# A change to a kernel

A Trainium2 kernel in raw Bass. Each change is traced through the code before it is run; then its result is given, and at the end why.

## The inputs

From the reference program:

~~~python
D_MODEL = 1024
BATCH = 1
SEQ = 256
DEPTH = 2
GRID_W = 64
N_MIXERS = 2
NA_HEADS = 16
NA_HEAD_DIM = D_MODEL // NA_HEADS
NA_KH = 8
NA_KW = 16
DA_HEADS = 8
DA_HEAD_DIM = D_MODEL // (2 * DA_HEADS)
Q_BLOCK = 128
T5_BUCKETS = 32
T5_MAX_DIST = 128
D_FF = 2816
CONV_WIDTH = 3
PLE_DIM = 256
N_NORMS = 5
N_A_LAYERS = (DEPTH + 1) // 2
N_B_LAYERS = DEPTH // 2
EPS = 1e-6
DEPTH_2 = 1
HG_HEADS = 4
HG_KDIM = 128
HG_VDIM = 128
HG_FDIM = HG_HEADS * HG_KDIM
HG_WIDTH = HG_HEADS * HG_VDIM
CHUNK = 64
MLA_HEADS = 4
Q_LORA = 256
KV_LORA = 128
NOPE_DIM = 128
ROPE_DIM = 64
V_DIM = 128
QK_DIM = NOPE_DIM + ROPE_DIM
MLA_WIDTH = MLA_HEADS * V_DIM
QBLOCK = 128
ROPE_THETA = 10000.0
MIX_WIDTH = HG_WIDTH + MLA_WIDTH
IN_SIZES = (HG_FDIM, HG_FDIM, HG_WIDTH, HG_WIDTH, Q_LORA, KV_LORA, ROPE_DIM)
IN_WIDTH = sum(IN_SIZES)
_drawn_inputs = setup_inputs
def setup_inputs(seed=0):
    out = dict(first_inputs(seed))
    for name, value in second_inputs(seed + 1).items():
        if name != "x":
            out[name + "_2"] = value
    return out
def setup_inputs(seed=0):
    import zlib
    import numpy as np
    out = dict(_drawn_inputs(seed))
    spreads = {}
    factors = {'ffn_conv_b': 3.507,
     'ln_ffn1_2': 8.0,
     'ln_mix_2': 6.291,
     'hg_out_norm_2': 26.36,
     'q_a_norm_2': 8.0,
     'kv_a_norm_2': 24.4,
     'ln_ffn2_2': 27.742,
     'ln_ple_2': 64.0,
     'ln_final_2': 8.238,
     'p_2': 3.441,
     'w_ple_gate_2': 5.162,
     'w_ple_proj_2': 3.444}
    for name, (base, spread) in spreads.items():
        noise = np.random.default_rng([zlib.crc32(name.encode()), seed]).standard_normal(out[name].shape)
        drawn = base * np.exp(spread * noise) if base else spread * noise
        out[name] = __import__('jax').numpy.asarray(drawn.astype(out[name].dtype))
    for name, factor in factors.items():
        out[name] = (out[name] * factor).astype(out[name].dtype)
    return out
~~~

## The kernel

This version passes the check below. Parts that the changes do not touch are left out, as marked.

~~~python
from contextlib import ExitStack
import math
import numpy as np
import concourse.bass as bass
from concourse import mybir
ALU = mybir.AluOpType
ACT = mybir.ActivationFunctionType
F32 = mybir.dt.float32
F32R = mybir.dt.float32r
I32 = mybir.dt.int32
AX = mybir.AxisListType
P = 128
S = 256
T = S // P
D = 1024
KT = D // P
BANK = 512
F = 2816
FT = F // P
FB = 256
STEPS = F // FB
EPS = 1e-6
NEG = -1e30
SLAB = 2048
RAW = 3
RING = 5
WORK = 4
NA_HEADS, NA_DIM = 16, 64
NA_ROWS, NA_W, RPB_H, RPB_W = 4, 64, 15, 31
DA_HEADS = 8
LAMBDA_INIT = 0.8 - 0.6 * math.exp(-0.3)
BUCKET_LO = [0, 1, 2, 3, 4, 5, 6, 7, 8, 12, 16, 23, 32, 46, 64, 91, S]
HG_HEADS, HG_DIM = 4, 128
HGW = HG_HEADS * HG_DIM
MLA_HEADS, NOPE, ROPE, VD = 4, 128, 64, 128
QK = NOPE + ROPE
# ... lines 37 to 42 stand in the diff
G_QA, G_SUBLN, N_VEC = 80, 83, 84
N_EARLY = 56
N_CONV = 3 * FT + FT
EARLY_UP = FT - 4
COLUMN_SLABS = {0: [0, 1, 4, 5, 8, 9, 10, 11], 3: [2, 3, 4, 5, 8, 9, 10, 11]}
VALUE_SLABS = {0: [2, 6], 3: [0, 6]}
BANK_ORDER = {0: "c0 c1 c2 c3 taps v0.0 v0.1 T0 c4 V0 T1 c5 V1 c6 c7 v1.0 v1.1 T2 V2 T3 c8 V3 c9 c10 o0 c11 c12 c13"
                 " c14 T4 c15 V4 T5 V5 T6 T7 V6 V7 o1",
              3: "v0.0 n1 v0.1 c0 c1 c2 c3 c4 c5 c6 T0 c7 V0 T1 v1.0 V1 v1.1 T2 V2 T3 c8 V3 c9 c10 o0 c11 c12 c13"
                 " c14 T4 c15 V4 T5 V5 T6 T7 V6 V7 o1"}
def plan(w):
    slabs = []
    G = {}
    H = {}
    B = {}
    count = {"g": 0, "h": 0, "used": 0, "down": 0, "acc": 0, "x": 0}
    evacuations, FREE = [0] * WORK, []
    ev = []
    E = {}
    cols = [0, 0]
    X = {}
    ACC = {}
    def stage(name, groups, steps=()):
        G[name] = count["g"]
        for i in range(groups):
            if i in steps:
                FREE.append(("split", count["h"] + max(n for n, at in enumerate(steps) if at == i) + 1))
            else:
                evacuations[count["g"] % WORK] += 1
                FREE.append(("read", evacuations[count["g"] % WORK]))
            count["g"] += 1
        count["h"] += len(steps)
# ... lines 75 to 108 left out
    for ph, kind in enumerate(PHASES):
# ... lines 110 to 116 left out
        if kind in ("na", "da"):
# ... lines 118 to 137 left out
            for i in range(12):
                if i in COLUMN_SLABS[ph]:
                    n = COLUMN_SLABS[ph].index(i)
# ... lines 141 to 147 left out
        elif kind in ("ffn", "glu"):
# ... lines 149 to 160 left out
            B[f"tiles{ph}"] = (0, FT, 2 * FT, 3 * FT)[(1, 4, 6, 8).index(ph)]
# ... lines 162 to 176 left out
        else:
# ... lines 178 to 184 left out
            norm_stage(ph, 1)
            for t in range(T):
                normalized(f"hg.{t}")
            stage("hf0", 1)
            stage("c1", 1)
            stage("hf1", 1)
            for c0, n, bank in ((4 * HGW, QLORA + KVLORA + ROPE, "c1"), (HGW, HGW, "hf1")):
                for kh in range(2):
                    n_slab(win, kh, c0, n, "used" if kh == 0 else ("bank", G[bank]))
            stage("m", 2, (0, 1) * 3)
            stage("hq0", 1)
            t_slab(win, 0, G["hq0"])
            stage("q", 4)
            add(w["w_q_up_2"][0].rearrange("(k p) n -> p k n", p=P), 2, MLA_HEADS * QK, ("bank", G["q"] + 3))
            stage("kn", 2)
            stage("vm", 2)
            add(w["w_kv_up_2"][0].rearrange("(k p) n -> p k n", p=P), 1, MLA_HEADS * (NOPE + VD),
                ("bank", G["vm"] + 1))
            stage("hq1", 1)
            t_slab(win, 256, G["hq1"])
            stage("qt", 4)
            stage("cum", 2)
            stage("kt", 2)
            stage("hi", 2)
            for kh in range(2):
                n_slab(win, kh, 2 * HGW, HGW, "used" if kh == 0 else ("bank", G["hi"] + 1))
            for kh in range(2):
                n_slab(win, kh, 3 * HGW, HGW, "used" if kh == 0 else ("gate", T))
            for u in range(MLA_HEADS):
                stage(f"T7.{u}", 1)
                if u == MLA_HEADS - 1:
# ... lines 216 to 222 stand in the diff
            stage("om", 2, (0, 1))
            B["wo7"] = len(slabs)
            acc_slabs(w["w_out_2"][0], ph)
        if kind in ("na", "da"):
            order = ("post0", "pre0", "post1", "pre1")
        else:
            order = ("post0", "post1", "pre0", "pre1") if kind == "ffn" else ("pre0", "pre1")
        for name in order:
            n = 3 if kind == "ple" and name == "pre1" else 2
            event(f"{name[:-1]}{ph if name[:4] == 'post' else ph + 1}.{name[-1]}", 1,
                  1.0 / D if kind == "ffn" and name[:4] == "post" else None, n, n)
    return slabs, G, H, B, ev, E, X, ACC, FREE, cols[0]
def two_blocks(nc, w, out):
    slabs, G, H, B, EV, E, X, ACC, FREE, n_cols = plan(w)
    n_slabs = len(slabs)
    ctx = ExitStack()
    with ctx:
        def sb(name, shape, dt=F32):
            return ctx.enter_context(nc.sbuf_tensor(name, shape, dt))
        def sem(name):
            return ctx.enter_context(nc.semaphore(name))
        acc = ctx.enter_context(nc.psum_tensor("acc", [P, 4, BANK], F32))
        work = ctx.enter_context(nc.psum_tensor("work", [P, WORK, BANK], F32))
        raw = sb("raw", [P, RAW, SLAB])
        w_hi = sb("w_hi", [P, RING, SLAB], F32R)
        w_lo = sb("w_lo", [P, RING, SLAB], F32R)
        x = sb("x", [P, T, D])
        xn = sb("xn", [P, T, D])
        pts7 = sb("pts7", [P, 2, BANK])
        hT_both = sb("hT_both", [P, KT, 2, S], F32R)
        hT_hi, hT_lo = hT_both[:, :, 0, :], hT_both[:, :, 1, :]
# ... lines 254 to 269 left out
        rinv = sb("rinv", [P, 4, 4])
        coef = sb("coef", [P, 4, 2])
        grow = sb("grow", [P, 4, T])
        lamc = sb("lamc", [P, 4])
        lame = sb("lame", [P, 2])
        subg = sb("subg", [P, 1])
        trig = sb("trig", [P, 2, T, 32])
        posi = sb("posi", [P, T], I32)
        posf = sb("posf", [P, T])
        Z = sb("Z", [P, 12800])
        def z(a, b, shape=None, parts=P):
            v = Z[0:parts, a:b]
            if shape is None:
                return v
            names = "abcd"[:len(shape)]
            return v.rearrange(f"p ({' '.join(names)}) -> p {' '.join(names)}",
                               **{n: s for n, s in zip(names[1:], shape[1:])})
        qT, kT, vtok = z(0, 2048, (KT, S)), z(2048, 4096, (KT, S)), z(4096, 6144, (T, D))
        bias = z(6144, 9216, (8, 384))
        wmask = z(12504, 12568)
        rpb, sc, pts = z(7680, 9432), z(9432, 11480, (4, BANK)), z(11480, 12504, (2, BANK))
        cbuf, glu, hid32 = z(0, 512, (2, S)), z(512, 1024, (2, S)), z(1024, 1536, (2, S))
        gsum = z(1536, 2048, (2, S))
        pp, prow = z(2048, 4096, (T, D)), z(4096, 4608, (T, 256))
        hq, lg, kin = z(0, 1024, (4, S)), z(1024, 2048, (T, HGW)), z(2048, 3072, (T, HGW))
        hk, bT, hv = z(3072, 4096, (4, S)), z(4096, 5120, (4, S)), z(5120, 6144, (T, HGW))
        lbr, lbt = z(5120, 6144, (2, HGW)), z(4608, 5120)
        qtok = z(3072, 4992, (T, 5 * QK))
        cn, qrt, rt = z(9728, 10496, (T, 384)), z(9728, 10496, (T, 6 * ROPE)), z(10496, 11776, (4, T * 5, 32))
        qn, kn, vm = z(6144, 7168, (4, S)), z(7168, 8192, (4, S)), z(8192, 9216, (T, 512))
        qr, kr = z(9216, 9728, (2, S)), gb[:, HGW:HGW + S]
# ... lines 301 to 307 stand in the diff
        invf, ang, rot, turns = z(4096, 4128), z(4128, 4256, (2, T, 32)), z(4256, 4384), z(4384, 4512)
        ebr = z(9216, 9728, None, 8)
        junk = z(10240, 12288, (4, BANK))
        rb, rb7 = z(12504, 12760), gb[:, HGW + S:HGW + 2 * S]
        tT = sb("tT", [8, 32])
        eb_dram = nc.dram_tensor("eb", (8, 512), F32, kind="Internal").ap()
        landed = [sem(f"landed{i}") for i in range(RAW)]
        hi_done, lo_done = sem("hi_done"), sem("lo_done")
        used, down_done, acc_full = sem("slab_used"), sem("down_done"), sem("acc_full")
        gate_full, gate_read, gate_ready = sem("gate_full"), sem("gate_read"), sem("gate_ready")
        bank_full = [sem(f"bank_full{i}") for i in range(WORK)]
        bank_free = [sem(f"bank_free{i}") for i in range(WORK)]
        x_loaded = [sem(f"x_loaded{i}") for i in range(T)]
        taps_loaded = sem("taps_loaded")
        first_row, rows_loaded, late_rows_loaded, ident_ready, freq_ready = sem("first_row"), sem("rows_loaded"), sem("late_rows_loaded"), sem("ident_ready"), sem("freq_ready")
        lam_loaded, lam_sum, lam_exp = sem("lam_loaded"), sem("lam_sum"), sem("lam_exp")
        pos_loaded, rot_ready, trig_ready = sem("pos_loaded"), sem("rot_ready"), sem("trig_ready")
        t5_loaded, eb_stored = sem("t5_loaded"), sem("eb_stored")
        bias_dma, consts_ready = sem("bias_dma"), sem("consts_ready")
        rpb_loaded, wmask_ready, table_ready = sem("rpb_loaded"), sem("wmask_ready"), sem("table_ready")
        gb_loaded = sem("gb_loaded")
        prow_loaded = sem("prow_loaded")
        sq_done, rstd_done = sem("sq_done"), sem("rstd_done")
        xn_ready, x_ready = sem("xn_ready"), sem("x_ready")
        part_hi, part_ready = sem("part_hi"), sem("part_ready")
        s_full, s_free, max_done = sem("s_full"), sem("s_free"), sem("max_done")
        exp_done, w_ready = sem("exp_done"), sem("w_ready")
        conv_done, act_done = sem("conv_done"), sem("act_done")
        hid_done = sem("hid_done")
        hid_hi_done, hid_ready, sig_done = sem("hid_hi_done"), sem("hid_ready"), sem("sig_done")
        rope_done = sem("rope_done")
# ... lines 339 to 341 left out
        dec_in, dec_done, qk_ready, mask_ready = sem("dec_in"), sem("dec_done"), sem("qk_ready"), sem("mask_ready")
# ... lines 343 to 351 left out
        def evacuated(eng, g):
            kind, n = FREE[g]
            if kind == "split":
                eng.wait_ge(part_ready, n)
            else:
                eng.wait_ge(bank_free[g % WORK], n)
        def open_bank(pe, g):
            if g >= WORK:
                evacuated(pe, g - WORK)
# ... lines 361 to 397 left out
        def split_done(eng, ph, t, k):
            eng.wait_ge(part_ready, H[f"n{ph}.{t}"] - 8 + split_order(ph).index(k) + 1)
# ... lines 400 to 409 left out
        def ple_index(ph):
            return (2, 5, 9).index(ph)
# ... lines 412 to 449 left out
        def _(pool):
# ... lines 451 to 464 left out
            def powers(name):
                while raised[0] <= names.index(name):
# ... lines 467 to 532 left out
            for ph in range(1, 10):
# ... lines 534 to 540 left out
                if ph == 7:
                    powers("ckv1")
                    def fall(i):
                        m = LEVELS[i]
                        bv = bT.rearrange("p a (b r) -> p (a b) r", r=2 * m)
                        dv = dec[i % 2].rearrange("p (b r) -> p b r", r=2 * m)
# ... lines 547 to 549 left out
                        pool.tensor_tensor(dv[:, :, 0:n], bv[:, :, 0:n], over(bv[:, :, m - 1], n), ALU.subtract)\
                            .then_inc(dec_in, 1)
                    for g in range(2):
                        evacuated(pool, G["cum"] + g)
                    fall(0)
                    link(pool.memset(lmask[:, :, :], 1))
                    for i, m in enumerate(LEVELS):
                        done = mask_ready if i == len(LEVELS) - 1 else None
# ... lines 558 to 567 left out
                    evacuated(pool, G["T7.3"])
                    pool.memset(A[:, 0:8, :], 0.0).then_inc(a_cleared, 1)
                    for i in range(2, len(LEVELS) - 1):
                        fall(i)
                    bv = bT.rearrange("p h (c r) -> p h c r", c=4)
                    dv = dec[1].rearrange("p (h c r) -> p h c r", h=4, c=4)
                    last = bv[:, :, :, CHUNK - 1]
                    pool.wait_ge(qk_ready, len(LEVELS) - 2)
                    pool.tensor_tensor(dv[:, :, 0:2, :], bv[:, :, 0:2, :], over(last[:, :, 0:2], CHUNK), ALU.subtract)
                    pool.tensor_copy(dv[:, :, 2, :], bv[:, :, 2, :])
                    link(pool.tensor_tensor(dv[:, :, 3, :], bv[:, :, 3, :], over(last[:, :, 2], CHUNK), ALU.add))
                    pool.tensor_tensor(dv[:, :, 0, :], dv[:, :, 0, :], over(last[:, :, 1], CHUNK), ALU.subtract)\
# ... lines 580 to 582 left out
        def _(act):
            fed = [0]
            def feed(upto):
                while fed[0] < min(upto, n_slabs):
                    n = fed[0]
                    act.wait_ge(landed[n % RAW], 16 * (n // RAW + 1))
                    if n >= RING:
                        released(act, n - RING)
                    size = slabs[n][1] * slabs[n][2]
                    act.activation(w_hi[:, n % RING, 0:size], raw[:, n % RAW, 0:size], ACT.Copy).then_inc(hi_done, 1)
                    fed[0] += 1
# ... lines 594 to 608 left out
            def tile_parts(ph, t, steps=range(8)):
                if ph < 10:
                    for i in steps:
                        if i >= 2:
                            act.wait_ge(part_ready, H[f"n{ph}.{t}"] - 8 + i - 1)
                        elif (ph, t) in ACC_TURN:
                            act.wait_ge(turn_full, 2 * ACC_TURN.index((ph, t)) + i + 1)
# ... lines 616 to 665 left out
            def scales_out(ph):
                act.wait_ge(scales_full, UNSCALED.index(ph) + 1)
# ... lines 668 to 889 left out
            def weights_turned7(u):
                if u >= 2:
                    full(act, G[f"V7.{u - 2}"])
                g = G[f"T7.{u}"]
                evac(g, pts7[:, u % 2, :].rearrange("p (a b) -> p a b", a=4), bank(g, 4))
# ... lines 895 to 951 left out
            def mixer(b):
# ... lines 953 to 973 left out
                def decay(i):
                    m = LEVELS[i]
                    act.wait_ge(dec_in, i + 1)
                    dv = dec[i % 2].rearrange("p (b h r) -> p b h r", h=2, r=m)
                    act.activation(dv[:, :, 0, :], dv[:, :, 0, :], ACT.Exp, scale=-1.0)
                    src = bT.rearrange("p a (b h r) -> p (a b) h r", h=2, r=m)[:, :, 1, :] if m == 64 else dv[:, :, 1, :]
                    act.activation(dv[:, :, 1, :], src, ACT.Exp).then_inc(dec_done, 1)
# ... lines 981 to 994 left out
                        split(aux_hi[:, i, t * P:(t + 1) * P], bank(G["m"] + t)[:, i * P:(i + 1) * P],
                              vecT[:, G_QA + i:G_QA + i + 1])
                scales_out(7)
                feed(b + 8)
                log_forget(0)
                log_forget(1)
                feed(b + 9)
                for t in range(T):
                    evac(G["q"] + 2 * t, qtok[:, t, 0:512], bank(G["q"] + 2 * t))
                    evac(G["q"] + 2 * t + 1, qtok[:, t, 512:768], bank(G["q"] + 2 * t + 1)[:, 0:256])
                for i in range(2):
                    evac(G["kn"] + i, kn[:, 2 * i:2 * i + 2, :], bank(G["kn"] + i, 2))
                for t in range(T):
                    evac(G["vm"] + t, vm[:, t, :], bank(G["vm"] + t))
                feed(b + 11)
                for t in range(T):
                    evac(G["qt"] + t, backwards(qn[:, :, t * P:(t + 1) * P]), bank(G["qt"] + t, 4))
                evac(G["qt"] + 2, backwards(qr.rearrange("p a (t c) -> p (a t) c", t=T)), bank(G["qt"] + 2, 4))
                evac(G["qt"] + 3, kr, bank(G["qt"] + 3)[:, 0:S])
                for i in range(2):
                    evac(G["cum"] + i, bT[:, 2 * i:2 * i + 2, :], bank(G["cum"] + i, 2))
                for i in range(2):
                    evac(G["kt"] + i, hk[:, 2 * i:2 * i + 2, :], bank(G["kt"] + i, 2))
                feed(b + 13)
                decay(0)
                exps7(0)
                exps7(1)
                for t in range(T):
                    full(act, G["hi"] + t)
                    act.activation(hv[:, t, :], bank(G["hi"] + t), ACT.Copy, scale=root(t))\
                        .then_inc(bank_free[(G["hi"] + t) % WORK], 1)
                weights_turned7(0)
# ... lines 1027 to 1034 stand in the diff
                decay(2)
                for t in range(T):
# ... lines 1037 to 1046 stand in the diff
                act.wait_ge(dec_in, len(LEVELS))
                dv = dec[1].rearrange("p (h c r) -> p h c r", h=4, c=4)
                act.activation(dv[:, :, 0:2, :], dv[:, :, 0:2, :], ACT.Exp, scale=-1.0)
                act.activation(dv[:, :, 2:4, :], dv[:, :, 2:4, :], ACT.Exp).then_inc(dec_done, 1)
                feed(b + 17)
                act.wait_ge(gate_read, T)
                for t in range(T):
                    act.activation(gate[:, t, :], gate[:, t, :], ACT.Silu).then_inc(gate_ready, 1)
                evac(G["cross"], A[:, 8:12, :], bank(G["cross"], 4))
                for t in range(T):
                    full(act, G["ho"] + t)
                    for h in range(HG_HEADS):
                        square_sum(xn[:, t, h * P:(h + 1) * P], bank(G["ho"] + t)[:, h * P:(h + 1) * P],
                                   E[f"hg{t}"][1] + h)
                for t in range(T):
                    full(act, G["om"] + t)
                    split(hT_hi[:, 0:4, t * P:(t + 1) * P], bank(G["om"] + t, 4))
            act.dma_start(vrow[0:KT, :], rows[0][0].rearrange("(r p) -> r p", p=P)).then_inc(first_row, 16)
            for t in range(T):
                pre(0, t)
            act.dma_start(z(11864, 12120), bass.AP(w["da_lambda"].tensor, 0, [[0, P], [1, 256]])).then_inc(lam_loaded, 16)
            with nc.allow_non_contiguous_dma(reason="256 positions and 256 table entries, once"):
                act.dma_start(posi[:, :], w["positions_2"][0].rearrange("(t p) -> p t", p=P)).then_inc(pos_loaded, 16)
                act.dma_start(tT[:, :], w["t5_table"].rearrange("b h -> h b")).then_inc(t5_loaded, 16)
            gains(w["norm_g"][0, 1], D)
            evacuated(act, G["vec"])
            tile_parts(0, 0)
            tile_parts(0, 1)
            act.wait_ge(hi_done, 1)
            fed[0] = 1
            feed(3)
            columns_out(0, 0)
# ... lines 1079 to 1108 left out
        def _(dve):
# ... lines 1110 to 1114 left out
            def feed(upto):
                while fed[0] < min(upto, n_slabs):
                    n = fed[0]
                    dve.wait_ge(hi_done, n + 1)
                    size = slabs[n][1] * slabs[n][2]
                    dve.tensor_tensor(w_lo[:, n % RING, 0:size], raw[:, n % RAW, 0:size],
                                      w_hi[:, n % RING, 0:size].bitcast(F32), ALU.subtract).then_inc(lo_done, 1)
                    fed[0] += 1
# ... lines 1123 to 1330 left out
            def scaled_outputs(ph, q):
                i, c = E[f"o{ph}.{q}"]
                dve.wait_ge(rstd_done, i + 3)
                for u in range(4 * q, 4 * q + 4):
                    evacuated(dve, G[f"V{ph}.{u}"])
# ... lines 1336 to 1434 left out
            def output7(u):
                g = G[f"V7.{u}"]
                dve.wait_ge(exp_done, exps_before(7) + 2 * (u + 1))
                link(dve.reciprocal(rinv[:, u % 4, 0:2], rsum[:, u % 4, 0:2]))
                full(dve, g)
                col = u * VD + HGW
                for a in range(2):
                    ins = dve.tensor_scalar(xn[:, 1 - a, col:col + VD], bank(g)[:, a * VD:(a + 1) * VD],
                                            rinv[:, u % 4, a:a + 1], None, ALU.mult)
                ins.then_inc(bank_free[g % WORK], 1)
# ... lines 1445 to 1457 left out
            def ffn(ph, kind):
# ... lines 1459 to 1464 left out
                for c in range(FT):
# ... lines 1466 to 1472 left out
                    evacuated(dve, g)
                    if c == 0:
                        dve.wait_ge(scales_ready, UNSCALED.index(ph) + 1)
# ... lines 1476 to 1497 left out
                    evacuated(dve, g + 1)
# ... lines 1499 to 1542 left out
            def mixer(b):
                def latents(t):
                    i, c = E[f"ckv{t}"]
                    dve.wait_ge(rstd_done, i + 1)
                    g, cq = G[f"c{t}"], E[f"cq{t}"][1]
                    r = E[f"pre7.{t}"][1]
                    dve.tensor_scalar(cn[:, t, 0:QLORA], bank(g)[:, 0:QLORA], rstd[:, cq:cq + 1], rstd[:, r:r + 1],
                                      ALU.mult, ALU.mult)
                    dve.tensor_scalar(cn[:, t, QLORA:384], bank(g)[:, QLORA:384], rstd[:, c:c + 1], rstd[:, r:r + 1],
                                      ALU.mult, ALU.mult)\
                        .then_inc(bank_free[g % WORK], 1)
                def forget(t):
                    dve.wait_ge(f_sig, t + 1)
                    link(dve.tensor_tensor(lg[:, t, :], lg[:, t, :], lbr[:, 1, :], ALU.mult))
                    link(dve.tensor_tensor(lg[:, t, :], lg[:, t, :], lbr[:, 0, :], ALU.add))
                    dve.tensor_scalar(lg[:, t, :], lg[:, t, :], 1e-19, None, ALU.max).then_inc(f_ready, 1)
                    evacuated(dve, G[f"hf{t}"])
                    dve.tensor_tensor(kin[:, t, :], kin[:, t, :], lbr[:, 1, :], ALU.mult).then_inc(kin_ready, 1)
                def rope():
                    for i in range(4):
                        evacuated(dve, G["q"] + i)
                    dve.wait_ge(trig_ready, 1)
                    heads = qtok.rearrange("p t (h c) -> p t h c", h=5)
                    turned_heads = qrt.rearrange("p t (h c) -> p t h c", h=6)
                    x1, x2 = heads[:, :, :, NOPE:NOPE + 32], heads[:, :, :, NOPE + 32:QK]
                    sin, cos = [bass.AP(trig[:, i, :, :].tensor, trig[:, i, :, :].offset,
                                        [trig[:, i, :, :].ap[0], [32, T], [0, 5], [1, 32]]) for i in range(2)]
                    tmp = [rt[:, i, :, :].rearrange("p (t h) c -> p t h c", t=T) for i in range(4)]
                    for i, (u, v) in enumerate(((x1, cos), (x2, sin), (x2, cos), (x1, sin))):
                        ins = dve.tensor_tensor(tmp[i], u, v, ALU.mult)
                    link(ins)
                    dve.tensor_tensor(turned_heads[:, :, 0:5, 0:32], tmp[0], tmp[1], ALU.subtract)
                    link(dve.tensor_tensor(turned_heads[:, :, 0:5, 32:64], tmp[2], tmp[3], ALU.add))
                    dve.tensor_copy(qrt[:, :, 5 * ROPE:6 * ROPE], qrt[:, :, 4 * ROPE:5 * ROPE]).then_inc(rope_done, 1)
# ... lines 1577 to 1583 stand in the diff
                    dve.tensor_tensor(o[:, :, 1, :], qv[:, :, 1, :], dv[:, :, 1, :], ALU.mult).then_inc(qk_ready, 1)
                def gather(i):
                    for q in range(2):
# ... lines 1587 to 1593 stand in the diff
                def query(i):
                    g = G[f"hq{i}"]
                    full(dve, g)
                    dve.wait_ge(scales_ready, UNSCALED.index(7) + 1)
                    dve.tensor_tensor(hq[:, 2 * i:2 * i + 2, :], bank(g, 2),
                                      bass.AP(rb7.tensor, rb7.offset, [rb7.ap[0], [0, 2], [1, S]]), ALU.mult)\
                        .then_inc(bank_free[g % WORK], 1)
                feed(b + 4)
                tile_parts(7, 1)
                for t in range(T):
                    i, r = E[f"pre7.{t}"]
                    dve.wait_ge(rstd_done, i + 1)
                    dve.tensor_scalar(minus_r[:, t:t + 1], rstd[:, r:r + 1], -1.0, None, ALU.mult).then_inc(minus_ready, 1)
                latents(0)
                feed(b + 5)
                forget(0)
                latents(1)
                feed(b + 7)
                for i in range(3):
                    for t in range(T):
                        tile = slice(t * P, (t + 1) * P)
                        split(aux_lo[:, i, tile], bank(G["m"] + t)[:, i * P:(i + 1) * P], aux_hi[:, i, tile],
                              H["m"] - 5 + 2 * i + t, vecT[:, G_QA + i:G_QA + i + 1])
                forget(1)
                query(0)
                feed(b + 9)
                rope()
                query(1)
                feed(b + 12)
                for i in range(2):
                    evacuated(dve, G["kt"] + i)
                for i in range(2):
                    evacuated(dve, G[f"hq{i}"])
                feed(b + 13)
                scores7(0)
                scores7(1)
                keyed(0)
                feed(b + 14)
                scores7(2)
# ... lines 1633 to 1664 stand in the diff
                def gated(t):
                    i, c = E[f"hg{t}"]
                    dve.wait_ge(rstd_done, i + 1)
                    g, v = G["ho"] + t, xn[:, t, 0:HGW]
                    dve.tensor_tensor(v.rearrange("p (h c) -> p h c", h=4), bank(g, 4),
                                      over(rstd[:, c:c + 4], P), ALU.mult).then_inc(bank_free[g % WORK], 1)
                    evacuated(dve, g)
                    link(dve.tensor_tensor(v, v, gb[:, 0:HGW], ALU.mult))
                    dve.tensor_tensor(v, v, gate[:, t, :], ALU.mult).then_inc(xn_ready, 1)
                gated(0)
                gated(1)
                for t in range(T):
                    tile = slice(t * P, (t + 1) * P)
                    split(hT_lo[:, 0:4, tile], bank(G["om"] + t, 4), hT_hi[:, 0:4, tile], H["om"] - 1 + t)
            g = G["vec"]
            full(dve, g)
            dve.tensor_copy(vecT[:, 0:KT], bank(g)[:, 0:KT]).then_inc(bank_free[g % WORK], 1)
            normed(0, 0)
            evacuated(dve, g)
            def lambdas():
                dve.wait_ge(lam_loaded, 16)
                link(dve.tensor_tensor(lamp, lamr[:, :, 0, :], lamr[:, :, 1, :], ALU.mult))
                dve.tensor_reduce(lamc[:, 0:2], lamp, AX.X, ALU.add).then_inc(lam_sum, 1)
            def rotary():
                dve.wait_ge(pos_loaded, 16)
                dve.wait_ge(freq_ready, 1)
                link(dve.tensor_copy(posf[:, :], posi[:, :]))
                for i in range(2):
                    for t in range(T):
                        ins = dve.tensor_scalar(ang[:, i, t, :], invf, posf[:, t:t + 1], None, ALU.mult)
                link(ins)
                flat = ang.rearrange("p a b c -> p (a b c)")
# ... lines 1697 to 1716 left out
            def taps_out():
# ... lines 1718 to 1726 left out
                evacuated(dve, g)
# ... lines 1728 to 1749 left out
        def _(pe):
# ... lines 1751 to 1912 left out
            def unit_scores(ph, u):
                for i in range(2):
                    evacuated(pe, G[f"c{ph}.{4 * (u // 2) + 2 * i + u % 2}"])
# ... lines 1916 to 1931 left out
            def unit_values(ph, u):
                g = G[f"V{ph}.{u}"]
                b = open_bank(pe, g)
                for j in range(2 if ph == 0 else 1):
                    evacuated(pe, G[f"T{ph}.{u}"] + j)
# ... lines 1937 to 1945 left out
            def output_turn(ph, q):
                if ph == 0:
                    evacuated(pe, G[f"V0.{4 * q + 3}"])
                for t in range(T):
                    if ph == 3:
                        pe.wait_ge(xn_ready, X[f"o3.{q}.{t}"])
# ... lines 1952 to 2172 left out
            def mixer(b):
# ... lines 2174 to 2190 left out
                def gate_piece(t, kh):
                    v = slab(b + 10 + kh)
                    if kh == 0:
                        pe.wait_ge(s_free, units_before[7] + t + 1)
                    for k in range(4):
                        ins = product3(acc[:, t, :], both(hT, every, 4 * kh + k, cols(t)), both(v, every, k, every),
                                       kh == 0 and k == 0, kh == 1 and k == 3)
                    if kh == 1:
                        ins.then_inc(gate_full, 1)
                    elif t == 1:
                        ins.then_inc(used, 1)
                def scores(pair):
                    heads = (2 * pair, 2 * pair + 1)
                    for a in range(2):
                        for u in heads:
                            p = slice(64 * (u % 2), 64 * (u % 2) + 64)
                            pe.matmul(acc[:, u, cols(a, S)], qr[p, pair, cols(1 - a)], kr[p, :], start=True, stop=False)
                        for u in heads:
                            ins = pe.matmul(acc[:, u, cols(a, S)], qn[:, u, cols(1 - a)], kn[:, u, :],
                                            start=False, stop=True)
                            if a == 1:
                                ins.then_inc(s_full, 1)
                def weights(u):
                    pe.wait_ge(exp_done, exps_before(7) + 2 * (u + 1))
                    turn(G[f"T7.{u}"], [sc7[:, u, a * S + k * P:a * S + (k + 1) * P] for k in range(T) for a in range(2)])
                def outputs(u):
                    evacuated(pe, G[f"T7.{u}"])
                    g = G[f"V7.{u}"]
                    d = open_bank(pe, g)
                    for a in range(2):
                        for k in range(T):
                            ins = pe.matmul(d[:, cols(a)], pts7[:, u % 2, cols(2 * k + a)], vm[:, k, cols(u)],
# ... lines 2223 to 2229 stand in the diff
                        g = G[f"lev{i}"] + j
                        d = open_bank(pe, g)
                        for h in range(2):
                            for t in range(T):
                                ins = pe.matmul(d[:, cols(2 * h + t)], k[:, 2 * j + h, cols(t)], q[:, 2 * j + h, cols(t)],
                                                start=True, stop=True)
                        ins.then_inc(bank_full[g % WORK], 1)
                n = B["wo7"]
                def late_piece(t, half):
                    if t == 0 and half == 0:
                        pe.wait_ge(part_ready, H["omla"])
                        pe.wait_ge(gate_read, T)
                        pe.wait_ge(s_free, units_before[7] + MLA_HEADS)
                    v = slab(n + half)
                    for k in range(4):
                        ins = product3(acc[:, 2 * t + half, :], both(aux, every, k, cols(t)), both(v, every, k, every),
                                       k == 0, False)
                    if t == 1:
                        ins.then_inc(used, 1)
                latents(0, 0)
                turn_x(7, 1)
                latents(0, 1)
                forget(0, 0)
                forget(0, 1)
                latents(1, 0)
                latents(1, 1)
                forget(1, 0)
                forget(1, 1)
                for t in range(T):
                    evacuated(pe, G[f"c{t}"])
                    turn(G["m"] + t, [cn[:, t, cols(i)] for i in range(3)])
                turn_scales(7)
# ... lines 2262 to 2286 left out
                for i in range(4):
                    evacuated(pe, G["q"] + i)
                for t in range(T):
                    turn(G["qt"] + t, [qtok[:, t, h * QK:h * QK + NOPE] for h in range(MLA_HEADS)])
                pe.wait_ge(rope_done, 1)
                turn(G["qt"] + 2, [qrt[:, t, cols(i)] for i in range(2) for t in range(T)])
                turn(G["qt"] + 3, [qrt[:, t, cols(2)] for t in range(T)])
                pe.wait_ge(lg_ready, T)
                for i in range(2):
                    g = G["cum"] + i
                    d = open_bank(pe, g)
                    for h in range(2):
                        for t in range(T):
                            ins = pe.matmul(d[:, cols(2 * h + t)], lg[:, t, cols(2 * i + h)], U[:, :], start=True, stop=True)
                    ins.then_inc(bank_full[g % WORK], 1)
                pe.wait_ge(kin_ready, T)
                for i in range(2):
                    turn(G["kt"] + i, [kin[:, t, cols(2 * i + h)] for h in range(2) for t in range(T)])
                values(0, 0)
                values(1, 0)
                for i in range(2):
                    evacuated(pe, G["kn"] + i)
                for i in range(4):
                    evacuated(pe, G["qt"] + i)
                scores(0)
                values(0, 1)
                values(1, 1)
                for t in range(T):
                    evacuated(pe, G["vm"] + t)
                weights(0)
                weights(1)
                scores(1)
                outputs(0)
# ... lines 2320 to 2354 stand in the diff
                        evacuated(pe, G["cross"])
                    for h in range(HG_HEADS):
                        if t:
                            pe.matmul(d[:, cols(h)], A[:, 8 + h, :], hv[:, 0, cols(h)], start=True, stop=False)
                        ins = pe.matmul(d[:, cols(h)], A[:, 2 * h + t, :], hv[:, t, cols(h)], start=t == 0, stop=True)
                    ins.then_inc(bank_full[(G["ho"] + t) % WORK], 1)
                late_piece(1, 0)
                pe.wait_ge(xn_ready, X["hg.0"])
                turn(G["om"], [xn[:, 0, cols(i)] for i in range(4)])
                late_piece(1, 1)
                pe.wait_ge(xn_ready, X["hg.1"])
                turn(G["om"] + 1, [xn[:, 1, cols(i)] for i in range(4)])
                for t in range(T):
                    pe.wait_ge(part_ready, H["om"] - 1 + t)
                    for half in range(2):
                        acc_piece(n + 2 + half, t, half, 0, False, True).then_inc(acc_full, 1)
                        if t == 1 and half == 0:
                            turn_x(8, 0)
            pe.wait_ge(ident_ready, 1)
            keep_busy(10)
            pe.wait_ge(first_row, 16)
            turn(G["vec"], [vrow[0:KT, :]])
            keep_busy(5)
            turn_x(0, 0)
            keep_busy(8)
            for ph, kind in enumerate(PHASES):
                if kind in ("na", "da"):
                    if ph == 0:
                        turn_x(0, 1)
                        keep_busy(2)
                        attention0()
# ... lines 2386 to 2413 left out
~~~

## The check

Each version is built for the chip and then run in the instruction-level simulator with its race detector on. The run must end, and the outputs must be finite and agree with the reference within bounds. A version can fail by a data race, a semaphore race, a deadlock, NaN or inf, wrong values, a read of memory that it has not written, or a refusal by the build. The simulator fills memory that was never written with NaN and refuses most reads of bytes that still belong to an earlier tile.

## Change 1, to the kernel above

~~~diff
--- before.py
+++ after.py
@@ -37,6 +37,7 @@
 QLORA, KVLORA = 256, 128
 CHUNK = 64
 LEVELS = [64, 32, 16, 8, 4, 2, 1, 0]
+LEVEL_ORDER = [0, 1, 2, 3, 4, 7, 5, 6]
 PHASES = ["na", "ffn", "ple", "da", "ffn", "ple", "glu", "mix", "glu", "ple"]
 UNSCALED = [1, 4, 6, 7, 8]
 GAIN = [0, 8, 16, 24, 32, 40, 48, 56, 64, 72]
@@ -216,7 +217,7 @@
                     stage("lev0", 2)
                 stage(f"V7.{u}", 1)
             stage("omla", 2, (0, 1))
-            for i in range(1, len(LEVELS)):
+            for i in LEVEL_ORDER[1:]:
                 stage(f"lev{i}", 2)
             stage("cross", 1)
             stage("ho", 2)
@@ -301,7 +302,8 @@
         sc7 = z(9728, 11776, (4, BANK))
         gate, A = z(6144, 7168, (T, HGW)), z(9728, 11264, (12, P))
         lmask = z(1024, 2048).bitcast(I32).rearrange("p (l t) -> p l t", l=8)
-        dec, qk = [z(11776, 12800), z(7168, 8192)], [z(2048, 3072), z(8192, 9216)]
+        dec = [z(11776, 12800), z(7168, 8192)]
+        qk = [z(2048, 3072) if i in (0, 1, 3, 5, 7) else z(8192, 9216) for i in range(len(LEVELS))]
         U = sb("U", [P, P])
         vrow, crow, wrow = z(11480, 11608), z(11608, 11864, (2, P)), z(12248, 12376)
         lamr, lamp = z(11864, 12120, (2, 2, 64)), z(12120, 12248, (2, 64))
@@ -1027,8 +1029,8 @@
                 weights_turned7(1)
                 feed(b + 14)
                 exps7(2)
+                weights_turned7(2)
                 exps7(3)
-                weights_turned7(2)
                 weights_turned7(3)
                 decay(1)
                 feed(b + 15)
@@ -1037,10 +1039,10 @@
                     full(act, G["omla"] + t)
                     split(aux_hi[:, :, t * P:(t + 1) * P], backwards(bank(G["omla"] + t, 4)))
                 decay(3)
+                decay(4)
                 act.wait_ge(gate_full, T)
                 for t in range(T):
                     act.activation(gate[:, t, :], acc[:, t, :], ACT.Copy, scale=root(t)).then_inc(gate_read, 1)
-                decay(4)
                 decay(5)
                 decay(6)
                 feed(b + 16)
@@ -1577,7 +1579,7 @@
                 def keyed(i):
                     m = LEVELS[i]
                     halves = dict(h=2, r=m)
-                    dv, o = [v.rearrange("p (b h r) -> p b h r", **halves) for v in (dec[i % 2], qk[i % 2])]
+                    dv, o = [v.rearrange("p (b h r) -> p b h r", **halves) for v in (dec[i % 2], qk[i])]
                     kv, qv = [v.rearrange("p a (b h r) -> p (a b) h r", **halves) for v in (hk, hq)]
                     dve.wait_ge(dec_done, i + 1)
                     dve.tensor_tensor(o[:, :, 0, :], kv[:, :, 0, :], dv[:, :, 0, :], ALU.mult)
@@ -1587,7 +1589,7 @@
                         g = G[f"lev{i}"] + q
                         full(dve, g)
                         if i:
-                            evacuated(dve, G[f"lev{i - 1}"] + q)
+                            evacuated(dve, G[f"lev{LEVEL_ORDER[LEVEL_ORDER.index(i) - 1]}"] + q)
                         m = lmask[:, i, :]
                         dve.copy_predicated(A[:, 4 * q:4 * q + 4, :], bass.AP(m.tensor, m.offset, [m.ap[0], [0, 4], [1, P]]),
                                             bank(g, 4)).then_inc(bank_free[g % WORK], 1)
@@ -1633,32 +1635,32 @@
                 scores7(3)
                 output7(0)
                 output7(1)
-                output7(2)
-                output7(3)
-                keyed(1)
                 dve.wait_ge(mask_ready, 1)
                 dve.wait_ge(a_cleared, 1)
                 gather(0)
+                output7(2)
+                keyed(1)
+                output7(3)
                 keyed(2)
                 gather(1)
                 for t in range(T):
                     tile = slice(t * P, (t + 1) * P)
                     split(aux_lo[:, :, tile], backwards(bank(G["omla"] + t, 4)), aux_hi[:, :, tile], H["omla"] - 1 + t)
-                feed(b + 15)
                 keyed(3)
                 gather(2)
                 keyed(4)
+                feed(b + 15)
                 gather(3)
                 keyed(5)
                 gather(4)
+                gather(7)
                 keyed(6)
                 gather(5)
                 dve.wait_ge(dec_done, len(LEVELS))
-                d3, o3 = [v.rearrange("p (h t) -> p h t", h=4) for v in (dec[1], qk[1])]
+                d3, o3 = [v.rearrange("p (h t) -> p h t", h=4) for v in (dec[1], qk[7])]
                 dve.tensor_tensor(o3[:, :, P:S], hq[:, :, P:S], d3[:, :, P:S], ALU.mult)
                 dve.tensor_tensor(o3[:, :, 0:P], hk[:, :, 0:P], d3[:, :, 0:P], ALU.mult).then_inc(qk_ready, 1)
-                gather(len(LEVELS) - 2)
-                gather(len(LEVELS) - 1)
+                gather(6)
                 feed(b + 16)
                 dve.wait_ge(gb_loaded, 16 * 5)
                 dve.wait_ge(gate_ready, T)
@@ -2223,7 +2225,7 @@
                                             start=k == 0, stop=k == 1)
                     ins.then_inc(bank_full[g % WORK], 1)
                 def level(i):
-                    q, k = [qk[i % 2].rearrange("p (h t) -> p h t", h=4)] * 2 if LEVELS[i] else (hq, hk)
+                    q, k = [qk[i].rearrange("p (h t) -> p h t", h=4)] * 2 if LEVELS[i] else (hq, hk)
                     if LEVELS[i]:
                         pe.wait_ge(qk_ready, i + 1)
                     for j in range(2):
@@ -2320,35 +2322,35 @@
                 outputs(1)
                 gate_piece(0, 0)
                 weights(2)
+                level(0)
                 weights(3)
-                level(0)
                 outputs(2)
                 gate_piece(1, 0)
                 outputs(3)
+                level(1)
                 evacuated(pe, G["V7.3"])
                 for t in range(T):
                     turn(G["omla"] + t, [xn[:, t, cols(4 + i)] for i in range(4)])
-                level(1)
                 gate_piece(0, 1)
                 level(2)
                 gate_piece(1, 1)
                 level(3)
                 late_piece(0, 0)
                 level(4)
+                level(7)
                 level(5)
+                level(6)
                 late_piece(0, 1)
-                level(6)
-                level(7)
                 pe.wait_ge(qk_ready, len(LEVELS))
                 g = G["cross"]
                 d = open_bank(pe, g)
-                o3 = qk[1].rearrange("p (h t) -> p h t", h=4)
+                o3 = qk[7].rearrange("p (h t) -> p h t", h=4)
                 for h in range(HG_HEADS):
                     ins = pe.matmul(d[:, cols(h)], o3[:, h, 0:P], o3[:, h, P:S], start=True, stop=True)
                 ins.then_inc(bank_full[g % WORK], 1)
                 for i in range(2):
                     evacuated(pe, G["hi"] + i)
-                    evacuated(pe, G["lev7"] + i)
+                    evacuated(pe, G["lev6"] + i)
                 for t in range(T):
                     d = open_bank(pe, G["ho"] + t)
                     if t:
~~~

### Trace

1. Hunks in order.
 - `LEVEL_ORDER` is new; `plan` stages the lev groups in that order, which changes work-bank numbers.
 - `qk` becomes eight entries over z(2048,3072) and z(8192,9216).
 - ACT: `weights_turned7(2)` moves before `exps7(3)`; `decay(4)` moves before the `gate_full` wait.
 - `keyed` and `level` index `qk[i]`; `gather` waits on the predecessor in `LEVEL_ORDER`.
 - DVE: gather(0) precedes output7(2), keyed(1) precedes output7(3), `feed(b + 15)` comes later, gather(7) follows gather(4), gather(6) is last.
 - PE: level(0) before weights(3), level(1) before the omla turns, level(7) before level(5), level(6) before late_piece(0,1); the ho wait names lev6.

2. Group numbers, taking T7.0 as 0: T0=0, V0=1, T1=2, V1=3, T2=4, V2=5, T3=6, lev0=7,8, V3=9, omla=10,11, lev1=12,13, lev2=14,15, lev3=16,17, lev4=18,19, lev7=20,21, lev5=22,23, lev6=24,25, cross=26, ho=27,28. Banks are these modulo 4, up to a common shift.
 PE opens T0, T1, V0, V1, T2(4), lev0(7,8), T3(6), V2(5), V3(9), lev1(12,13), omla(10,11), lev2 and onward. Per residue:
 - 0: 0,4,8,12
 - 1: 1,5,9,13
 - 2: 2,6,10,14
 - 3: 3,7,11,15
 Each is ascending, so `bank_full` and `bank_free` counts still belong to the right group. After lev2, PE issue order equals stage order.

3. Does level(0) before weights(3) close a cycle? It needs `qk_ready` 1, given by keyed(0) before scores7(2). Group 7 waits for V1, evacuated by output7(1). Group 8 waits for T2, evacuated by `weights_turned7(2)`.
 That ACT call needs `full` of V7.0 and T7.2, both issued earlier by PE, and now precedes `exps7(3)`. T7.2 needs the exponentials of unit 2, not those of unit 3. DVE reaches output7(1) after scores7(3), whose scores PE issued in scores(1). No printed edge leads back to weights(3).

4. Can gather(0) stand before output7(2)? It waits for `mask_ready`, `a_cleared` and lev0 full. `a_cleared` follows `evacuated(pool, G["T7.3"])`. `weights_turned7(3)` needs `full(act, G["V7.1"])` and PE weights(3). Weights(3) opens group 6 after T1 and needs `exps7(3)`; neither needs output7(2).
 V2 waits only for V0, and V3 waits for V2, which output7(2) frees before keyed(1). Pool's lines 558-567 are left out, so their extra waits cannot be read; the printed ones close.
 A[:,0:8] covers 9728..10752, inside sc7. The memset follows T7.3's evacuation, so PE's last sc7 read has completed before any gather writes A.

5. level(1) before omla: group 12 waits for 8 (gather(0)) and 13 waits for 9 (output7(3)). keyed(1) needs `decay(1)`, which ACT reaches after `weights_turned7(3)`. DVE then runs output7(3), whose V3 PE issued before level(1). The omla turns wait for V7.3, group 6 and group 7, all available. No cycle.

6. The two qk areas, writer by writer:
 - keyed(0) writes 2048..3072 as in the former arrangement.
 - keyed(1) overwrites it. Could PE still be reading level 0? gather(0) took `full` of both lev0 banks; the increment sits on the last matmul, and the Trainium skill's TensorE page says matmuls complete in program order. Closed.
 - keyed(2) first uses 8192..9216, which is vm. Its last readers are outputs(3); output7(3) waits for V7.3 full before keyed(2). Closed.
 - keyed(3) on 2048 follows gather(1).
 - keyed(4) on 8192 follows gather(2).
 - keyed(5) on 2048 follows gather(3).
 - keyed(6) on 8192 follows gather(4).
 - The final o3 on 2048 follows gather(5), hence level(5)'s reads.
 level and cross select the same entries, so reader and writer agree.

7. dec remains `dec[i % 2]`. keyed order is unchanged, and `qk_ready` still counts keyed 0..6 and then o3, so `wait_ge(qk_ready, i + 1)` in level(5) and level(6) still means 6 and 7. Level 7 takes hq and hk without that wait. Level(4) has already waited for `qk_ready` 5, and DVE waited for kt and hq evacuation before any keyed. Visibility is closed.

8. decay(4) before `gate_full`: it waits for dec_in 5, from fall(4). The visible Pool order places fall(2), fall(3), fall(4) after `a_cleared`; the buffer-reuse wait in lines 547-549 is left out. If it is for keyed(2), the earlier reader of dec[0], then keyed(2) needs output7(3), decay(2) and gather(0), none of which needs gate_read. `gate_full` itself needs level(2), then gate_piece(1,1); level(2) needs keyed(2) and the omla splits. ACT completes those splits before decay(3). late_piece(0,0) is not needed before decay(4). No cycle.

9. The tail: lev3 opens after lev1; lev4 (18,19) after gather(2). lev7 (20,21) needs gather(3), which precedes keyed(5). lev5 (22,23) needs gather(4), after keyed(5). lev6 (24,25) needs gather(7), which stands before keyed(6). Cross 26 needs gather(5), before o3. ho 27 and 28 need gather(5) and gather(6).
 gather(6) needs only level(6), issued by PE before cross. The predecessor waits are 4→7, 7→5 and 5→6, matching DVE order, so consecutive predicated writes to A are separated by a completion wait. The wait for lev6 covers the final writes before ho reads A. Closed.

10. Feeds: counting 2+2+1+1+1+1+2+2 slabs puts wo7 at b+12. late_piece(0,0) and (0,1) use b+12 and b+13, covered by DVE `feed(b + 14)`. Delaying b+14 holds its raw slot longer, but that slot is next needed by b+17; ACT's `feed(b + 16)` touches b+15, sharing a slot with b+12. Its w_hi slot waits for b+10, marked used at gate_piece(1,0). ACT's `feed(b + 17)` stops at b+16, using b+13's raw slot. No cycle.

11. pts7: `weights_turned7(2)` writes slot 0 after `full` of V7.0, and `weights_turned7(3)` slot 1 after V7.1. Thus the earlier outputs have finished reading.

12. Would the new merge order change values? It matters only if level masks overlap: writing the diagonal before levels 5 and 6 would then be overwritten. keyed computes a key half and a query half per block, so disjoint half masks plus a diagonal fit; A is cleared for the rest. The mask-building lines are left out, so the disjointness cannot be confirmed.

13. The riskiest new access is keyed(1) reusing 2048..3072, closed by gather(0)'s `full(dve, g)`; the vm overwrite is closed by output7(3). Bank order and waits agree everywhere printed. The remaining doubt is overlapping masks or an unseen Pool wait. The forecast is a pass.

Verdict before the run: it passes the check (chance of passing: 87 in 100).

### Result

The version passed the check. It also gave the right result on a Trainium2 chip.

## Why change 1 passed

A near version failed with a data race:

~~~text
RaceCondition: Single-core race (core 0)
READ(Z) without proper synchronization with prior op WRITE(Z) which is DVE instruction #1021, but this READ is only synchronized with DVE instructions through #1020.
Prior Instruction I-5122 : DVE TensorTensor wait:S[dec_done]>=2 out=[dt.float32@Z_set+8192:[[12800, 128], [64, 16], [1, 32]]] in=[dt.float32@Z_set+3072:[[12800, 128], [64, 16], [1, 32]], dt.float32@Z_set+7168:[[12800, 128], [64, 16], [1, 32]]] op=AluOpType.mult 
[cut]
~~~

From that version to this one:

~~~diff
--- before.py
+++ after.py
@@ -303,5 +303,6 @@
         gate, A = z(6144, 7168, (T, HGW)), z(9728, 11264, (12, P))
         lmask = z(1024, 2048).bitcast(I32).rearrange("p (l t) -> p l t", l=8)
-        dec, qk = [z(11776, 12800), z(7168, 8192)], [z(2048, 3072), z(8192, 9216)]
+        dec = [z(11776, 12800), z(7168, 8192)]
+        qk = [z(2048, 3072) if i in (0, 1, 3, 5, 7) else z(8192, 9216) for i in range(len(LEVELS))]
         U = sb("U", [P, P])
         vrow, crow, wrow = z(11480, 11608), z(11608, 11864, (2, P)), z(12248, 12376)
@@ -1579,5 +1580,5 @@
                     m = LEVELS[i]
                     halves = dict(h=2, r=m)
-                    dv, o = [v.rearrange("p (b h r) -> p b h r", **halves) for v in (dec[i % 2], qk[i % 2])]
+                    dv, o = [v.rearrange("p (b h r) -> p b h r", **halves) for v in (dec[i % 2], qk[i])]
                     kv, qv = [v.rearrange("p a (b h r) -> p (a b) h r", **halves) for v in (hk, hq)]
                     dve.wait_ge(dec_done, i + 1)
@@ -1657,5 +1658,5 @@
                 gather(5)
                 dve.wait_ge(dec_done, len(LEVELS))
-                d3, o3 = [v.rearrange("p (h t) -> p h t", h=4) for v in (dec[1], qk[1])]
+                d3, o3 = [v.rearrange("p (h t) -> p h t", h=4) for v in (dec[1], qk[7])]
                 dve.tensor_tensor(o3[:, :, P:S], hq[:, :, P:S], d3[:, :, P:S], ALU.mult)
                 dve.tensor_tensor(o3[:, :, 0:P], hk[:, :, 0:P], d3[:, :, 0:P], ALU.mult).then_inc(qk_ready, 1)
@@ -2225,5 +2226,5 @@
                     ins.then_inc(bank_full[g % WORK], 1)
                 def level(i):
-                    q, k = [qk[i % 2].rearrange("p (h t) -> p h t", h=4)] * 2 if LEVELS[i] else (hq, hk)
+                    q, k = [qk[i].rearrange("p (h t) -> p h t", h=4)] * 2 if LEVELS[i] else (hq, hk)
                     if LEVELS[i]:
                         pe.wait_ge(qk_ready, i + 1)
@@ -2344,5 +2345,5 @@
                 g = G["cross"]
                 d = open_bank(pe, g)
-                o3 = qk[1].rearrange("p (h t) -> p h t", h=4)
+                o3 = qk[7].rearrange("p (h t) -> p h t", h=4)
                 for h in range(HG_HEADS):
                     ins = pe.matmul(d[:, cols(h)], o3[:, h, 0:P], o3[:, h, P:S], start=True, stop=True)
~~~

The tightest place is `vm`, at `z(8192, 9216)`, which `outputs(3)` on PE still reads while DVE starts the keyed products. The change puts `keyed(1)` before `output7(3)`.

In the near version, `qk[i % 2]` sent `keyed(1)` to `qk[1]`, also `z(8192, 9216)`. The message fits: I-5122 waits `dec_done>=2`, reads 3072 (`hk`) and 7168 (`dec[1]`), and writes from 8192, so it is the first product of `keyed(1)`. The reader is cut. It is likely a `vm` operand in `outputs(3)`: `open_bank` there waits for `output7(2)`, whose last instruction directly precedes `keyed(1)`, matching a reader ordered through #1020 but not #1021.

The passing version gives level 1 `z(2048, 3072)`. Its earlier reader, `level(0)`, has finished because `gather(0)` takes `full` on both lev0 banks first. The vm bytes are first overwritten by `keyed(2)`, after the `full(dve, g)` for V7.3 in `output7(3)`. In the kernel before the change, `output7(3)` stood before `keyed(1)`.

The rule comes from the code, with the race reported by the message: overwrite a buffer that another engine reads only after a wait that covers its last reader. The skill's TensorE page adds that matmuls complete in program order, so one increment on the last covers the bank.

The trace in hindsight. The forecast was right, and step 6 decided it: `keyed(2)` is the first writer over `vm` and follows `output7(3)`.

Three overstatements, none changing the result. Step 4, "V2 waits only for V0": `outputs(2)` also takes `evacuated(pe, G["T7.2"])`. Step 8, "ACT completes those splits before decay(3)": ACT's `split(aux_hi...)` is only the high half, and DVE's `split(aux_lo...)` reads the same banks after `gather(1)`; neither needs `gate_read`. Step 9, "gather(6) needs only level(6)": it also waits for lev5's evacuation, and stands behind `dve.wait_ge(dec_done, len(LEVELS))` on DVE.

The bank residues, predecessor pairs and slab slots recount correctly from the printed lines.

Steps 4 and 8 rested on left-out Pool lines, step 10 partly on unprinted slab helpers, and step 12 on unprinted masks. The simulator pass settles the Pool waits and the merge order's values for this check. The chip's right result is separate evidence.

To carry over. When a change moves a producer ahead of a wait in a schedule with alternating buffers, list the old contents and last reader of each buffer at its first new write, not only the reuse between alternations.
